# A change to a kernel

A Trainium2 kernel in Tile for eight cores. Each change is traced through the code before it is run; then its result is given, and at the end why.

## The inputs

From the reference program:

~~~python
D_MODEL = 1024
BATCH = 1
SEQ = 1024
DEPTH = 1
GRID_W = 64
CTX_LEN = 256
MIX_W = D_MODEL
GDN_W = MIX_W // 2
GDN_DK = 128
GDN_DV = 128
GDN_HEADS = GDN_W // GDN_DV
SSM_W = MIX_W - GDN_W
SSM_HEADDIM = 64
SSM_HEADS = SSM_W // SSM_HEADDIM
SSM_GROUPS = 2
SSM_STATE = 128
SHORT_CONV = 3
CHUNK = 64
D_FF = ((8 * D_MODEL // 3 + 127) // 128) * 128
FFN_CONV = 3
EPS = 1e-6
GDN_SPLITS = (GDN_HEADS * GDN_DK, GDN_HEADS * GDN_DK, GDN_HEADS * GDN_DV, GDN_W, 2 * GDN_HEADS, 2 * GDN_HEADS)
SSM_SPLITS = (SSM_W, SSM_W, SSM_GROUPS * SSM_STATE, SSM_GROUPS * SSM_STATE, 2 * SSM_HEADS)
IN_DIM = sum(GDN_SPLITS) + sum(SSM_SPLITS)
GDN_CONV_CH = 2 * GDN_HEADS * GDN_DK + GDN_HEADS * GDN_DV
SSM_CONV_CH = SSM_W + 2 * SSM_GROUPS * SSM_STATE
kernel_name = 'hybrid_gdn_ssd_convglu_dit'
~~~

The reference program's inputs, by name, type and shape, before any split over the cores:

~~~text
x: bfloat16 [1, 1024, 1024]
c: bfloat16 [1, 1024]
ctx: bfloat16 [1, 256, 1024]
c_ctx: bfloat16 [1024]
w_ada: bfloat16 [1, 1024, 6144]
b_ada: bfloat16 [1, 6144]
norm1_g: bfloat16 [1, 1024]
w_in: bfloat16 [1, 1024, 3616]
gdn_conv_w: bfloat16 [1, 3, 1536]
gdn_A_log: bfloat16 [1, 2, 4]
gdn_dt_bias: bfloat16 [1, 2, 4]
gdn_norm_g: bfloat16 [1, 128]
ssm_conv_w: bfloat16 [1, 3, 1024]
ssm_conv_b: bfloat16 [1, 1024]
ssm_A_log: bfloat16 [1, 2, 8]
ssm_dt_bias: bfloat16 [1, 2, 8]
ssm_D: bfloat16 [1, 8]
ssm_norm_g: bfloat16 [1, 512]
w_out: bfloat16 [1, 1024, 1024]
norm2_g: bfloat16 [1, 1024]
ffn_w_gate: bfloat16 [1, 1024, 2816]
ffn_w_up: bfloat16 [1, 1024, 2816]
ffn_conv_w: bfloat16 [1, 3, 3, 2816]
ffn_conv_b: bfloat16 [1, 2816]
ffn_w_down: bfloat16 [1, 2816, 1024]
final_norm_g: bfloat16 [1024]
~~~

## The kernel

This version passes the check below. Parts that the changes do not touch are left out, as marked.

~~~python
import numpy as np
import ml_dtypes
import concourse.bass as bass
from concourse import mybir
from concourse.replica_groups import get_cc_xor_peer_info
BF = mybir.dt.bfloat16
F32 = mybir.dt.float32
AF = mybir.ActivationFunctionType
OP = mybir.AluOpType
GROUPS = [list(range(8))]
EPS = 1e-6
FT = (128, 128, 96)
# ... lines 13 to 22 left out
def _tables():
# ... lines 24 to 38 left out
    cb = np.concatenate(cols, axis=1).astype(ml_dtypes.bfloat16)
# ... lines 40 to 44 left out
def kernel(tc, ins, outs):
    nc = tc.nc
    V, A, T, G, SY = nc.vector, nc.scalar, nc.tensor, nc.gpsimd, nc.sync
# ... lines 48 to 61 left out
    with ExitStack() as es:
        cp = es.enter_context(tc.tile_pool(name="cp", bufs=1))
        pp = es.enter_context(tc.tile_pool(name="pp", bufs=8, space=bass.MemoryType.PSUM))
        wp = es.enter_context(tc.tile_pool(name="wp", bufs=1))
        mid = ExitStack()
        mp = mid.enter_context(tc.tile_pool(name="mp", bufs=1))
        def ps(dt=F32):
            if dt == F32:
                return pp.tile([128, 512], F32, name="psf", tag="ps")
            return pp.tile([128, 1024], BF, name="psb", tag="ps")
        def ct(shape, dt, name):
            return cp.tile(shape, dt, name=name)
        def mm(o, l, r, start, stop):
            T.matmul(o, l, r, start=start, stop=stop, skip_group_check=True)
        cb = ct([128, cb_np.shape[1]], BF, "cb")
        I = cb[:, 0:128]
        J = cb[:, 128:256]
        LE = cb[:, 256:384]
        SU = cb[:, 384:512]
        ONES = cb[:, 512:640]
        NEG = cb[:, 640:1152]
        M1 = cb[:, 1152:1280]
        LM = [cb[:, 1280 + 64 * i:1344 + 64 * i] for i in range(6)]
        Pm = ct([128, 128], BF, "Pm")
        hm = ct([128, 2], F32, "hm")
# ... lines 87 to 93 stand in the diff
        cvs_t = mp.tile([128, 3880], BF, name="cvs_t")
        gsend = cvs_t[:, 0:40].rearrange("p (j f) -> p j f", j=2)
        cva = cvs_t[:, 40:3880].rearrange("p (c f) -> p c f", c=6)
        cvr = [mp.tile([128, 1960 - 40 * i], BF, name=f"cvr{i}") for i in range(2)]
        cvbs = [cvr[0][:, 40:1960].rearrange("p (c f) -> p c f", c=3), cvr[1][:].rearrange("p (c f) -> p c f", c=3)]
        small = ct([128, 10, 4], F32, "small")
        xown = ct([128, 1024], BF, "xown")
        recv_t = ct([128, 8, 256], BF, "recv_t")
        gz = ct([128, 1024], BF, "gz")
        g1r = ct([128, 1024], BF, "g1r")
        g2r = ct([128, 1024], BF, "g2r")
        fgr = ct([128, 1024], BF, "fgr")
        nh = ct([128, 16], F32, "nh")
        nA = ct([128, 3], F32, "nA")
        V.memset(nh[:], -0.5)
        wg = wp.tile([128, 8, 352], BF, name="wg")
        wu = wp.tile([128, 8, 352], BF, name="wu")
        wo = wp.tile([128, 8, 1024], BF, name="wo")
        def span(n):
            if n == 0:
                return 0, slice(0, 128)
            if n == 1:
                return 1, slice(512, 640)
            if n < 6:
                return 0, slice((n - 1) * 128, n * 128)
            return 1, slice((n - 6) * 128, (n - 5) * 128)
        def gate(t, src=None):
            src = mods[:, 0, 0:1] if src is None else src
            V.tensor_copy(out=t, in_=src[0:t.shape[0]])
        def to_partner(c_, dst, src, sem):
            for arm in tc.SwitchCoreId([mybir.EngineType.Pool], n=128):
                peer = get_cc_xor_peer_info(arm.logical, 1)
                c_.remote_dma(dst, src, remote_sem=sem, pid=peer.peer_pid, routing_id=peer.peer_routing_id, dma_engine_mask=peer.peer_dma_mask)
                c_.wait_inc(sem, bin(peer.peer_dma_mask).count("1"), acquire=[dst])
        def rsq(o, ss, n, scale):
            V.tensor_scalar(out=o, in0=ss, scalar1=scale, scalar2=EPS, op0=OP.mult, op1=OP.add)
            G.tensor_tensor(out=o, in0=o, in1=nh[0:o.shape[0], 0:n], op=OP.pow)
        pzs = ExitStack()
# ... lines 132 to 137 stand in the diff
            junk = pa.tile([128, 1024], BF, name="junk")
            junkv = pa.tile([128, 1024], BF, name="junkv")
            rc = pa.tile([22, 128], BF, name="rc")
            rowsa = pa.tile([21, 128], BF, name="rowsa")
            rowsb = pa.tile([21, 128], BF, name="rowsb")
            xhl = pa.tile([2, 1024], BF, name="xhl")
            hx = pa.tile([128, 8, 642], BF, name="hx")
            win = pa.tile([128, 8, 6, 128], BF, name="win")
            wblk = pa.tile([128, 8, 32], BF, name="wblk")
            gc = cp.tile([128, 56], BF, name="gc")
            warm = pa.tile([128, 1], F32, name="warm")
            V.memset(warm[:], 0.0)
            A.activation(warm[:], warm[:], AF.Silu)
            SY.dma_start(out=rc[0:8, :], in_=ins["c"][0, :].rearrange("(a b) -> a b", b=128))
            A.dma_start(out=cb[:, 0:256], in_=cb_d[:, 0:256])
            SY.dma_start(out=rc[8:16, :], in_=ins["c_ctx"][:].rearrange("(a b) -> a b", b=128))
            SY.dma_start(out=rc[16:22, :], in_=ins["b_ada"][0, :].rearrange("(a b) -> a b", b=128))
# ... lines 155 to 183 left out
            SY.dma_start(out=rowsb[18:19, :], in_=scb[:, bass.ds(h * 128, 128)])
            SY.dma_start(out=rowsb[19:21, :], in_=scb[:, 512:1024].rearrange("a (g c) -> (a g) c", g=2)[:, bass.ds(gq * 128, 128)])
            ccol = pa.tile([128, 16], BF, name="ccol")
            bcol = pa.tile([128, 6], F32, name="bcol")
            pt = ps(BF)
            T.transpose(pt[:, 0:22], rc[:, :], cb[0:22, 0:22])
            A.activation(ccol[:], pt[:, 0:16], AF.Silu)
            V.tensor_copy(out=bcol[:], in_=pt[:, 16:22])
            cc = ccol[:].rearrange("p (s k) -> p s k", s=2)
            pmod = ps()
            for m in range(6):
                for k in range(8):
                    mm(pmod[:, 2 * m:2 * m + 2], wada[:, k, m * 128:(m + 1) * 128], cc[:, :, k], k == 0, k == 7)
            mine = pa.tile([128, 6, 2], F32, name="mine")
            V.tensor_tensor(out=mine[:], in0=pmod[:, 0:12].rearrange("p (m c) -> p m c", c=2),
                            in1=bcol[:].unsqueeze(2).to_broadcast([128, 6, 2]), op=OP.add)
            with tc.collective(replica_groups=GROUPS, shared_outs=[mods[:]], sems=1) as c_:
# ... lines 201 to 206 stand in the diff
            SY.dma_start(out=cb[:, 256:], in_=cb_d[:, 256:])
            SY.dma_start(out=hm[:], in_=hm_d[:])
            SY.dma_start(out=xown[:], in_=ins["x"][0, bass.ds(pid * 128, 128), :])
# ... lines 210 to 217 stand in the diff
            ev = [0]
            def scale_in(o, i, sc, bi, on_act):
                if on_act:
                    A.activation(o, i, AF.Identity, bias=bi, scale=sc)
                else:
                    V.tensor_scalar(out=o, in0=i, scalar1=sc, scalar2=bi, op0=OP.mult, op1=OP.add)
            def sumsq(i, o, on_act):
                P = i.shape[0]
                if on_act:
                    A.activation(junk[0:P, :], i, AF.Square, accum_out=o)
                else:
                    V.scalar_tensor_tensor(out=junkv[0:P, :], in0=i, scalar=1.0, in1=i, op0=OP.mult, op1=OP.mult, accum_out=o)
# ... lines 230 to 238 left out
            pt = ps(BF)
# ... lines 240 to 276 left out
            pt = ps(BF)
            T.transpose(pt[:, 0:21], rowsb[:, :], cb[0:21, 0:21])
            V.tensor_copy(out=tcol[:], in_=pt[:, 0:21])
            dg = pa.tile([128, 18, 128], BF, name="dg")
            for g in (1, 0, 2, 3, 4, 5):
                for k in range(3):
                    V.tensor_scalar(out=dg[:, k * 6 + g, :], in0=I, scalar1=tcol[:, k * 6 + g:k * 6 + g + 1], scalar2=None, op0=OP.mult)
            V.scalar_tensor_tensor(out=AB[:, 4, :], in0=mod[:, 32:40, 0], scalar=1.0, in1=cols[:, 8:16], op0=OP.add, op1=OP.mult)
            V.tensor_copy(out=AB[:, 5, :], in_=mod[:, 24:32, 0])
            FULL = [(0, 321), (321, 642)]
            XONLY = [(129, 386), (386, 642)]
            us = {}
            def project(c):
# ... lines 290 to 296 stand in the diff
                        mm(pj[:, 0:b - a], win[:, k, c, :], hx[:, k, a:b], k == 0, k == 7)
                    m = min(max(a, 129), b)
                    if m > a:
                        V.tensor_copy(out=u[:, a + 1:m + 1], in_=pj[:, 0:m - a])
                    V.tensor_copy(out=u[:, m + 2:b + 2], in_=pj[:, m - a:b - a])
            def conv1(c):
                u = us[c]
                g = (1, 0, 2, 3, 4, 5)[c]
                for u0, L, t0 in ((0, 128, 0), (130, 512, 128)):
# ... lines 306 to 308 left out
                    for k in range(3):
                        mm(pj[:, 0:L], dg[:, k * 6 + g, :], u[:, u0 + k:u0 + k + L], k == 0, k == 2)
                    if c < 3:
                        A.activation(cva[:, c, t0:t0 + L], pj[:, 0:L], AF.Silu)
# ... lines 313 to 316 left out
            with tc.collective(replica_groups=GROUPS, shared_outs=[t[:] for t in cvr], sems=2, alternate_barrier_sems=True) as c_:
                def gates():
# ... lines 319 to 329 left out
                    V.tensor_tensor(out=z6[:], in0=pv[:, :, 0:6], in1=ga6[:, 1, :].unsqueeze(1).to_broadcast([128, 5, 6]), op=OP.add)
                    V.scalar_tensor_tensor(out=ab6[:], in0=z6[:], scalar=-1.0, in1=z6[:], op0=OP.mult, op1=OP.min)
                    A.activation(be2[:], pv[:, :, 6:8], AF.Exp, scale=-1.0)
                    A.activation(ab6[:], ab6[:], AF.Exp)
                    A.activation(nA[:], ga6[:, 0, 0:3], AF.Exp)
                    A.activation(ab6[:], ab6[:], AF.Ln, bias=1.0)
                    V.tensor_scalar(out=be2[:], in0=be2[:], scalar1=1.0, scalar2=None, op0=OP.add)
                    V.reciprocal(be2[:], be2[:])
                    V.scalar_tensor_tensor(out=sp6[:], in0=z6[:], scalar=0.0, in1=ab6[:], op0=OP.max, op1=OP.add)
# ... lines 339 to 341 left out
                    V.tensor_copy(out=sms[:, 4:0:-1, 3:4], in_=be2[:, 1:5, 1:2])
                    smv = sms[:].rearrange("p s c -> p (s c)")
                    V.tensor_copy(out=gsend[:, 0], in_=smv)
                    V.tensor_tensor(out=gsend[:, 1], in0=smv, in1=gsend[:, 0], op=OP.subtract)
                    V.tensor_copy(out=small[:, 0, 0:3], in_=sp6[:, 0, 0:3])
# ... lines 347 to 355 stand in the diff
                        conv1(c - 1)
# ... lines 357 to 391 stand in the diff
        send = mp.tile([128, 8, 256], BF, name="send")
        zr = pz.tile([128, 1024], BF, name="zr")
        with tc.tile_pool(name="pm", bufs=1) as pm:
            def mt(shape, dt, name):
                return pm.tile(shape, dt, name=name)
            kqx = [mt([128, 2, 640], BF, f"kq{i}") for i in range(2)]
# ... lines 398 to 406 stand in the diff
            V.tensor_copy(out=cvb[:, 0, :], in_=cvx(1, 2)[:, ::-1])
            def kqs(a, n):
                w, tk = span(n)
                return kqx[w][:, a, tk]
            def cvs(c, n):
# ... lines 412 to 419 left out
            for (w, a, t0, L) in jobs:
                sq = pm.tile([128, 512], BF, name="sq", tag="sq", bufs=2)
                src = cvx(w, a)[:, t0:t0 + L]
                V.tensor_tensor(out=sq[:, 0:L], in0=src, in1=src, op=OP.mult)
                pn = ps()
                mm(pn[:, 0:L], ONES, sq[:, 0:L], True, True)
                if w == 0:
                    rn = kqx[0][:, a, t0:t0 + L]
                else:
                    rn = pm.tile([128, 512], BF, name="rn", bufs=3)
                A.activation(rn[:, 0:L], pn[:, 0:L], AF.Ln, bias=epsc[:, 0:1])
                pns.append(rn)
            sp = small[:, :, 0:3]
# ... lines 433 to 455 stand in the diff
            V.tensor_tensor(out=bex[:], in0=be, in1=ec[:, 0, :, 0], op=OP.mult)
            for (w, a, t0, L), rn in zip(jobs, pns):
                A.activation(rn[:, 0:L], rn[:, 0:L], AF.Exp, scale=-0.5, bias=epsc[:, 1:2] if a else 0.0)
                o = kqx[w][:, a, 640 - t0 - L:640 - t0][:, ::-1] if w else kqx[w][:, a, t0:t0 + L]
                V.tensor_tensor(out=o, in0=cvx(w, a)[:, t0:t0 + L], in1=rn[:, 0:L], op=OP.mult)
            G.tensor_copy(out=cvb[:, 1, :], in_=cvx(1, 3)[:, ::-1])
            A.copy(cvb[:, 2, :], cvx(1, 4)[:, ::-1])
            dec = mt([128, 10, 4, 128], BF, "dec")
            er = mt([128, 8, 3, 128], BF, "er")
            rhs = mt([128, 10, 2, 128], BF, "rhs")
            kd = mt([128, 10, 128], BF, "kd")
            xdt = mt([128, 10, 128], BF, "xdt")
            xde = mt([128, 10, 128], BF, "xde")
            Bt = mt([128, 10, 128], BF, "Bt")
            Am = mt([128, 10, 128], BF, "Am")
            qkd = mt([128, 8, 128], BF, "qkd")
            cbd = mt([128, 8, 2, 128], BF, "cbd")
            qd = mt([128, 8, 128], BF, "qd")
            cd = mt([128, 8, 2, 128], BF, "cd")
            Tm = mt([128, 10, 128], BF, "Tm")
            Um = mt([128, 10, 128], BF, "Um")
            uw = mt([128, 10, 2, 128], BF, "uw")
            MT = mt([128, 10, 128], BF, "MT")
            Bn = mt([128, 10, 128], F32, "Bn")
            PT = mt([128, 8, 128], BF, "PT")
            def decay(n):
                pd = ps()
                if n < 2:
# ... lines 484 to 500 stand in the diff
                pv = pt[:, 0:512].rearrange("p (c f) -> p c f", c=4)
                for c, src in enumerate((kqs(0, n), cvs(2, n), cvs(3, n), cvs(4, n))):
                    T.transpose(pv[:, c, :], src, I)
                V.tensor_scalar(out=rhs[:, n, 0, :], in0=pv[:, 1, :], scalar1=be[:, n:n + 1], scalar2=None, op0=OP.mult)
                A.mul(rhs[:, n, 1, :], pv[:, 0, :], bex[:, n:n + 1])
                A.mul(kd[:, n, :], pv[:, 0, :], ec[:, 1, n, 0:1])
                V.tensor_tensor(out=xdt[:, n, :].rearrange("p (c f) -> p c f", c=2), in0=pv[:, 2, :].rearrange("p (c f) -> p c f", c=2),
                                in1=sp[:, n, 1:3].unsqueeze(2).to_broadcast([128, 2, 64]), op=OP.mult)
                G.tensor_tensor(out=xde[:, n, :].rearrange("p (c f) -> p c f", c=2), in0=xdt[:, n, :].rearrange("p (c f) -> p c f", c=2),
                                in1=ec[:, 1, n, 1:3].unsqueeze(2).to_broadcast([128, 2, 64]), op=OP.mult)
                A.copy(Bt[:, n, :], pv[:, 3, :])
            def scores(n):
                w, tk = span(n)
                pk = ps()
                if n < 2:
                    mm(pk[:, 0:128], kqs(0, n), kqs(0, n), True, True)
                else:
                    mm(pk[:, 0:256], kqs(0, n), kqx[w][:, :, tk], True, True)
                    mm(pk[:, 256:384], cvs(4, n), cvs(5, n), True, True)
                V.scalar_tensor_tensor(out=Am[:, n, :], in0=pk[:, 0:128], scalar=be[:, n:n + 1], in1=dec[:, n, 3, :], op0=OP.mult, op1=OP.mult)
                if n >= 2:
                    m = n - 2
                    V.tensor_tensor(out=qkd[:, m, :], in0=pk[:, 128:256], in1=dec[:, n, 0, :], op=OP.mult)
                    V.tensor_tensor(out=cbd[:, m], in0=pk[:, 256:384].unsqueeze(1).to_broadcast([128, 2, 128]), in1=dec[:, n, 1:3, :], op=OP.mult)
                    G.tensor_tensor(out=qd[:, m, :], in0=kqs(1, n), in1=er[:, m, 0, :], op=OP.mult)
                    G.tensor_tensor(out=cd[:, m], in0=cvs(5, n).unsqueeze(1).to_broadcast([128, 2, 128]), in1=er[:, m, 1:3, :], op=OP.mult)
            def half(ap, b, which):
                return ap.rearrange("p n (k two b) -> p n k two b", two=2, b=b)[:, :, :, which, :]
            def inv_base(sl):
                t1 = pm.tile([128, 5, 128], BF, name="t1", tag="sq", bufs=2)
                V.tensor_tensor(out=t1[:], in0=Am[:, sl, :], in1=M1.unsqueeze(1).to_broadcast([128, 5, 128]), op=OP.mult)
                V.tensor_tensor(out=Tm[:, sl, :], in0=I.unsqueeze(1).to_broadcast([128, 5, 128]), in1=t1[:], op=OP.subtract)
                pt = ps(BF)
# ... lines 534 to 540 stand in the diff
                    p = ps()
                    return p[:, 0:320].rearrange("p (n k b) -> p n k b", n=5, b=b)
                pz_ = bank()
                for i in range(5):
# ... lines 545 to 550 stand in the diff
                for i in range(5):
                    n = sl.start + i
                    mm(pu[:, i], Tm[:, n, :], half(Z[:, i:i + 1, :], b, 1)[:, 0], False, True)
                if b < 64:
                    pq = bank()
# ... lines 556 to 561 stand in the diff
                    V.tensor_tensor(out=tv, in0=tv, in1=pq, op=OP.add)
            def solve(n):
                pu = ps()
                mm(pu[:, 0:256], Um[:, n, :], rhs[:, n].rearrange("p c f -> p (c f)"), True, True)
                A.copy(uw[:, n].rearrange("p c f -> p (c f)"), pu[:, 0:256])
            def transition(n):
                pw = ps()
                mm(pw[:, 0:128], uw[:, n, 1, :], kd[:, n, :], True, True)
                mm(pw[:, 128:256], kd[:, n, :], uw[:, n, 0, :], True, True)
                if n >= 2:
                    mm(pw[:, 256:384], uw[:, n, 1, :], qkd[:, n - 2, :], True, True)
                V.tensor_scalar(out=MT[:, n, :], in0=pw[:, 0:128], scalar1=-1.0, scalar2=None, op0=OP.mult)
                A.copy(Bn[:, n, :], pw[:, 128:256])
                if n >= 2:
                    V.tensor_tensor(out=PT[:, n - 2, :], in0=qd[:, n - 2, :], in1=pw[:, 256:384], op=OP.subtract)
            Sf = [mt([128, 128], F32, f"Sf{i}") for i in range(2)]
# ... lines 578 to 581 left out
            def hstep(n):
                pH = ps()
                mm(pH[:, 0:128], Bt[:, n, :], xde[:, n, :], True, True)
                a, bq = Hf[n % 2], Hf[(n + 1) % 2]
                if n == 0:
                    V.tensor_copy(out=bq[:], in_=pH[:, 0:128])
                else:
                    for c in range(2):
                        cs = slice(c * 64, (c + 1) * 64)
                        V.scalar_tensor_tensor(out=bq[:, cs], in0=a[:, cs], scalar=ec[:, 2, n, 1 + c:2 + c], in1=pH[:, cs], op0=OP.mult, op1=OP.add)
                G.tensor_copy(out=Hb[n + 1][:], in_=bq[:])
# ... lines 593 to 618 left out
            def own_gate():
                V.tensor_tensor(out=dd[:], in0=gc[:, bass.ds(48 + h * 2, 2)], in1=hm[:], op=OP.mult)
                V.tensor_tensor(out=dd[:, 0:1], in0=dd[:, 0:1], in1=dd[:, 1:2], op=OP.add)
                V.tensor_scalar(out=dD[:], in0=I, scalar1=dd[:, 0:1], scalar2=None, op0=OP.mult)
                hxo = pz.tile([128, 8, 128], BF, name="hxo")
                xso = zr
                so = pz.tile([128, 2], F32, name="so")
                A.activation(xso[:], xown[:], AF.Square, accum_out=so[:, 0:1])
                rsq(so[:, 1:2], so[:, 0:1], 1, 1.0 / 1024)
                V.tensor_scalar(out=xso[:], in0=xown[:], scalar1=so[:, 1:2], scalar2=None, op0=OP.mult)
                pt = ps(BF)
                for k in range(8):
                    T.transpose(pt[:, k * 128:(k + 1) * 128], xso[:, k * 128:(k + 1) * 128], I)
                for k in range(8):
                    A.activation(hxo[:, k, :], pt[:, k * 128:(k + 1) * 128], AF.Identity, bias=AB[:, 1, k:k + 1], scale=AB[:, 0, k:k + 1])
                for hf in range(2):
                    pz_ = ps()
                    for k in range(8):
                        mm(pz_[:], hxo[:, k, :], wz[hf][:, k, :], k == 0, k == 7)
                    A.copy(zr[:, hf * 512:(hf + 1) * 512], pz_[:])
            g0, g1 = slice(0, 5), slice(5, 10)
            for n in range(5):
                decay(n)
                tokens(n)
# ... lines 643 to 667 stand in the diff
                    output(n - 3)
            for n in range(5, 10):
                transition(n)
            for n in range(5, 10):
# ... lines 672 to 675 left out
        with tc.collective(replica_groups=GROUPS, shared_outs=[recv_t[:]], sems=1) as c_:
            (rv,) = c_.sems
            inc = c_.remote_dma_broadcast_einops(recv_t[:], send[:], remote_sem=rv, rearrange="R p S f -> S p R f")
            c_.wait_inc(rv, inc, acquire=[recv_t[:]])
        A.activation(gz[:], zr[:], AF.Silu)
        pzs.close()
        mid.close()
        wdp = es.enter_context(tc.tile_pool(name="wdp", bufs=1))
        wd = [wdp.tile([128, 8, 1024], BF, name=f"wd{i}") for i in range(3)]
        with tc.tile_pool(name="pf", bufs=1) as pf:
            def ft(shape, dt, name, bufs=1):
                return pf.tile(shape, dt, name=name, bufs=bufs)
# ... lines 688 to 694 left out
            jk = ft([128, 1024], BF, "jk")
# ... lines 696 to 703 left out
            mix = ft([128, 1024], BF, "mix")
            og = ft([128, 512], F32, "og")
            V.tensor_tensor(out=og[:], in0=po[:], in1=gz[:, 0:512], op=OP.mult)
            V.tensor_tensor(out=mix[:, 0:512].rearrange("p (k f) -> p k f", k=4), in0=og[:].rearrange("p (k f) -> p k f", k=4),
                            in1=st[:, 0:4].unsqueeze(2).to_broadcast([128, 4, 128]), op=OP.mult)
            V.tensor_scalar(out=mix[:, 512:1024], in0=yg[:], scalar1=st[:, 4:5], scalar2=None, op0=OP.mult)
            pt = ps(BF)
            for k in range(8):
                T.transpose(pt[:, k * 128:(k + 1) * 128], mix[:, k * 128:(k + 1) * 128], I)
            mixT = ft([128, 8, 128], BF, "mixT")
            V.tensor_scalar(out=mixT[:, 0:4, :].rearrange("p k f -> p (k f)"), in0=pt[:, 0:512], scalar1=cols[:, 16:17], scalar2=None, op0=OP.mult)
            V.tensor_tensor(out=mixT[:, 4:8, :], in0=pt[:, 512:1024].rearrange("p (k f) -> p k f", k=4),
                            in1=cols[:, 17:21].unsqueeze(2).to_broadcast([128, 4, 128]), op=OP.mult)
            x1 = ft([128, 1024], F32, "x1")
            x1n = ft([128, 1024], BF, "x1n")
            s2 = ft([128, 4], F32, "s2")
# ... lines 720 to 738 stand in the diff
            for f in range(3):
                G.memset(gp[f][:], 0.0)
# ... lines 741 to 806 stand in the diff
                for r in range(8):
                    for hf in range(2):
                        mm(pw[hf][:], arecv[f][0:P, r, :], wd[f][0:P, r, hf * 512:(hf + 1) * 512], f == 0 and r == 0, f == 2 and r == 7)
            fin = [ft([128, 8, 256], BF, f"fin{i}") for i in range(4)]
            xo = ft([128, 1024], BF, "xo")
            with tc.collective(replica_groups=GROUPS, shared_outs=[t[:] for t in fin], sems=4) as c_:
                for hf in range(2):
                    hs = slice(hf * 512, (hf + 1) * 512)
                    V.tensor_tensor(out=og[:], in0=pw[hf][:], in1=g2r[:, hs], op=OP.mult)
                    V.tensor_tensor(out=x1[:, hs], in0=og[:], in1=x1[:, hs], op=OP.add)
                    A.activation(jk[:, hs], x1[:, hs], AF.Square, accum_out=s2[:, 2 + hf:3 + hf])
                V.tensor_tensor(out=s2[:, 2:3], in0=s2[:, 2:3], in1=s2[:, 3:4], op=OP.add)
                rsq(s2[:, 3:4], s2[:, 2:3], 1, 1.0 / 1024)
                for i in range(4):
                    cs = slice(i * 256, (i + 1) * 256)
                    V.scalar_tensor_tensor(out=xo[:, cs], in0=x1[:, cs], scalar=s2[:, 3:4], in1=fgr[:, cs], op0=OP.mult, op1=OP.mult)
                    inc = c_.remote_dma_broadcast_einops(fin[i][:], xo[:, cs], remote_sem=c_.sems[i], repeat="R p f -> S p R f")
                    c_.wait_inc(c_.sems[i], inc, acquire=[fin[i][:]])
# ... lines 825 to 828 left out
~~~

## The check

Each version is built for the chip and then run in the instruction-level simulator with its race detector on. The run must end, and the outputs must be finite and agree with the reference within bounds. A version can fail by a data race, a semaphore race, a deadlock, NaN or inf, wrong values, a read of memory that it has not written, or a refusal by the build. The simulator fills memory that was never written with NaN and refuses most reads of bytes that still belong to an earlier tile. Tile gives a tile its slot at its first write; tiles of one tag take their slots in the order in which the code first writes them, while other ready work may be reordered; a deadlock over slots is found when the kernel is built.

## Change 1, to the kernel above

~~~diff
--- before.py
+++ after.py
@@ -87,7 +87,7 @@
         cols = ct([128, 21], F32, "cols")
         tcol = ct([128, 21], F32, "tcol")
         fw = ct([128, 3, 10], F32, "fw")
-        d9 = ct([128, 27, 128], BF, "d9")
+        d9 = ct([128, 9, 128], BF, "d9")
         mods = ct([128, 8, 12], F32, "mods")
         mod = mods[:].rearrange("p r (m c) -> p (r m) c", c=2)
         AB = ct([128, 6, 8], F32, "AB")
@@ -132,6 +132,7 @@
         pz = pzs.enter_context(tc.tile_pool(name="pz", bufs=1))
         wz = [pz.tile([128, 8, 512], BF, name=f"wz{i}") for i in range(2)]
         rowsf = pz.tile([10, 352], BF, name="rowsf")
+        Zt = [pz.tile([128, 5, 128], BF, name=f"Zt{i}") for i in range(6)]
         with tc.tile_pool(name="pa", bufs=1) as pa:
             wada = pa.tile([128, 8, 768], BF, name="wada")
             xin = pa.tile([128, 5, 1024], BF, name="xin")
@@ -201,6 +202,8 @@
                 (recv,) = c_.sems
                 inc = c_.remote_dma_broadcast_einops(mods[:], mine[:].rearrange("p m c -> p (m c)"), remote_sem=recv, repeat="R p f -> S p R f")
                 c_.wait_inc(recv, inc, acquire=[mods[:]])
+            SY.dma_start(out=rowsf[0:9, :], in_=ins["ffn_conv_w"][0].rearrange("a b f -> (a b) f"))
+            SY.dma_start(out=rowsf[9:10, :], in_=ins["ffn_conv_b"][:, :])
             for i in range(2, 6):
                 gate(win[:, 0, i, 0:1], mine[:, 0, 0:1])
                 SY.dma_start(out=win[:, :, i, :], in_=wsrc[:, :, bass.ds(c0s[i], 128)])
@@ -210,8 +213,8 @@
             for i, z0 in enumerate((1536, 2064)):
                 gate(wz[i][:, 0, 0:1], mine[:, 0, 0:1])
                 SY.dma_start(out=wz[i][:], in_=wsrc[:, :, z0:z0 + 512])
-            SY.dma_start(out=rowsf[0:9, :], in_=ins["ffn_conv_w"][0].rearrange("a b f -> (a b) f"))
-            SY.dma_start(out=rowsf[9:10, :], in_=ins["ffn_conv_b"][:, :])
+            gate(wo[:, 0, 0:1])
+            SY.dma_start(out=wo[:], in_=ins["w_out"][0].rearrange("(k p) c -> p k c", p=128))
             ss = pa.tile([128, 5], F32, name="ss")
             rs = pa.tile([128, 5], F32, name="rs")
             sh = pa.tile([2, 2], F32, name="sh")
@@ -290,7 +293,7 @@
                 u = pa.tile([128, 644], BF, name="u", bufs=3)
                 us[c] = u
                 for c0 in (0, 130, 643):
-                    G.memset(u[:, c0:c0 + 1], 0.0)
+                    V.memset(u[:, c0:c0 + 1], 0.0)
                 for a, b in (XONLY if c in (1, 5) else FULL):
                     pj = ps()
                     for k in range(8):
@@ -347,9 +350,34 @@
                     V.tensor_copy(out=small[:, 2:6, 0:3], in_=sp6[:, 1:5, 0:3])
                     V.tensor_copy(out=small[:, 0, 3:4], in_=be2[:, 0, 0:1])
                     V.tensor_copy(out=small[:, 2:6, 3:4], in_=be2[:, 1:5, 0:1])
+                def tables(c):
+                    if c < 2:
+                        dst, m0 = ((g1r, 16), (g2r, 40))[c]
+                        dgm = pa.tile([128, 8, 128], BF, name="dgm", bufs=2)
+                        for k in range(8):
+                            V.tensor_scalar(out=dgm[:, k, :], in0=I, scalar1=mod[:, m0 + k, 0:1], scalar2=None, op0=OP.mult)
+                        for hf in range(2):
+                            pb = ps()
+                            mm(pb[:], ONES, dgm[:, 4 * hf:4 * hf + 4, :], True, True)
+                            A.copy(dst[:, hf * 512:(hf + 1) * 512], pb[:])
+                        if c == 0:
+                            for i in range(6):
+                                G.memset(Zt[i][:], 0.0)
+                            for k in range(8):
+                                G.tensor_tensor(out=wo[:, k, :], in0=wo[:, k, :], in1=g1r[:], op=OP.mult)
+                        else:
+                            pt = ps(BF)
+                            for f, P in enumerate(FT):
+                                T.transpose(pt[0:P, f * 10:f * 10 + 10], rowsf[:, f * 128:f * 128 + P], cb[0:10, 0:10])
+                            for f, P in enumerate(FT):
+                                V.tensor_copy(out=fw[0:P, f, :], in_=pt[0:P, f * 10:f * 10 + 10])
+                    elif c == 3:
+                        for t in range(9):
+                            V.tensor_scalar(out=d9[0:96, t, 0:96], in0=cb[0:96, 0:96], scalar1=fw[0:96, 2, t:t + 1], scalar2=None, op0=OP.mult)
                 for c in range(7):
                     if c < 6:
                         project(c)
+                    tables(c)
                     if c == 0:
                         gates()
                     if c > 0:
@@ -357,35 +385,15 @@
                     if c in (3, 6):
                         i = c // 3 - 1
                         to_partner(c_, cvr[i][:], cvs_t[:, 1960 * i:1960 + 1920 * i], c_.sems[i])
-            def tail_tables():
-                pt = ps(BF)
-                for f, P in enumerate(FT):
-                    T.transpose(pt[0:P, f * 10:f * 10 + 10], rowsf[:, f * 128:f * 128 + P], cb[0:10, 0:10])
-                for f, P in enumerate(FT):
-                    V.tensor_copy(out=fw[0:P, f, :], in_=pt[0:P, f * 10:f * 10 + 10])
-                for f, P in enumerate(FT):
-                    for t in range(9):
-                        V.tensor_scalar(out=d9[0:P, f * 9 + t, 0:P], in0=cb[0:P, 0:P], scalar1=fw[0:P, f, t:t + 1], scalar2=None, op0=OP.mult)
-                for (dst, m0) in ((g1r, 16), (g2r, 40)):
-                    dgm = pa.tile([128, 8, 128], BF, name="dgm", bufs=2)
-                    for k in range(8):
-                        V.tensor_scalar(out=dgm[:, k, :], in0=I, scalar1=mod[:, m0 + k, 0:1], scalar2=None, op0=OP.mult)
-                    for hf in range(2):
-                        pb = ps()
-                        mm(pb[:], ONES, dgm[:, 4 * hf:4 * hf + 4, :], True, True)
-                        A.copy(dst[:, hf * 512:(hf + 1) * 512], pb[:])
-            tail_tables()
             psm = ps()
             for j in range(2):
                 mm(psm[:, 0:20], J, cvr[0][:, 20 * j:20 * j + 20], j == 0, j == 1)
             V.tensor_copy(out=small[:, 1, :], in_=psm[:, 0:4])
             V.tensor_copy(out=small[:, 6:10, :].rearrange("p n c -> p (n c)"), in_=psm[:, 4:20])
-            gate(wo[:, 0, 0:1])
             gate(wg[:, 0, 0:1])
             gate(wu[:, 0, 0:1])
             gate(fgr[:, 0:1])
             SY.dma_start(out=fgr[:], in_=ins["final_norm_g"][:].partition_broadcast(128))
-            SY.dma_start(out=wo[:], in_=ins["w_out"][0].rearrange("(k p) c -> p k c", p=128))
             SY.dma_start(out=wg[:], in_=ins["ffn_w_gate"][0].rearrange("(k p) c -> p k c", p=128))
             SY.dma_start(out=wu[:], in_=ins["ffn_w_up"][0].rearrange("(k p) c -> p k c", p=128))
             dump("small", small[:])
@@ -398,9 +406,6 @@
             epsc = mt([128, 2], F32, "epsc")
             V.memset(epsc[:, 0:1], EPS)
             V.memset(epsc[:, 1:2], float(np.log(128.0 ** -0.5)))
-            Zt = [mt([128, 5, 128], BF, f"Zt{i}") for i in range(6)]
-            for i in range(6):
-                G.memset(Zt[i][:], 0.0)
             def cvx(w, c):
                 return cva[:, c] if w == 0 else cvbs[c // 3][:, c % 3]
             cvb = mt([128, 3, 640], BF, "cvb")
@@ -433,23 +438,18 @@
             be = small[:, :, 3]
             g3 = mt([128, 10, 3], F32, "g3")
             V.scalar_tensor_tensor(out=g3[:], in0=sp, scalar=-1.0, in1=nA[:].unsqueeze(1).to_broadcast([128, 10, 3]), op0=OP.mult, op1=OP.mult)
-            ghl = mt([128, 2, 10, 3], BF, "ghl")
-            V.tensor_copy(out=ghl[:, 0], in_=g3[:])
-            V.tensor_tensor(out=ghl[:, 1], in0=g3[:], in1=ghl[:, 0], op=OP.subtract)
+            gb = mt([128, 10, 3], BF, "gb")
+            V.tensor_copy(out=gb[:], in_=g3[:])
             pcol = ps()
             for i, m in enumerate((LE, SU, ONES)):
-                for j in range(2):
-                    mm(pcol[:, i * 30:(i + 1) * 30], m, ghl[:, j].rearrange("p n c -> p (n c)"), j == 0, j == 1)
-            X = mt([128, 2, 10, 3, 128], BF, "X")
-            for j in range(2):
-                eng = V
-                eng.tensor_tensor(out=X[:, j, 0:2, 0, :], in0=LE.unsqueeze(1).to_broadcast([128, 2, 128]),
-                                  in1=ghl[:, j, 0:2, 0:1].to_broadcast([128, 2, 128]), op=OP.mult)
-                for s in (2, 6):
-                    eng = G if j and s == 6 else V
-                    eng.tensor_tensor(out=X[:, j, s:s + 4].rearrange("p n c i -> p (n c) i"),
-                                      in0=LE.unsqueeze(1).to_broadcast([128, 12, 128]),
-                                      in1=ghl[:, j, s:s + 4].rearrange("p n c -> p (n c)").unsqueeze(2).to_broadcast([128, 12, 128]), op=OP.mult)
+                mm(pcol[:, i * 30:(i + 1) * 30], m, gb[:].rearrange("p n c -> p (n c)"), True, True)
+            X = mt([128, 10, 3, 128], BF, "X")
+            V.tensor_tensor(out=X[:, 0:2, 0, :], in0=LE.unsqueeze(1).to_broadcast([128, 2, 128]),
+                            in1=gb[:, 0:2, 0:1].to_broadcast([128, 2, 128]), op=OP.mult)
+            for eng, a, b in ((V, 2, 6), (G, 6, 10)):
+                eng.tensor_tensor(out=X[:, a:b].rearrange("p n c i -> p (n c) i"),
+                                  in0=LE.unsqueeze(1).to_broadcast([128, 12, 128]),
+                                  in1=gb[:, a:b].rearrange("p n c -> p (n c)").unsqueeze(2).to_broadcast([128, 12, 128]), op=OP.mult)
             ec = mt([128, 3, 10, 3], F32, "ec")
             A.activation(ec[:].rearrange("p a n c -> p (a n c)"), pcol[:, 0:90], AF.Exp)
             bex = mt([128, 10], F32, "bex")
@@ -484,17 +484,14 @@
                     mm(pd[:, 384:512], I, NEG[:, 384:512], True, False)
                 else:
                     mm(pd[:], I, NEG, True, False)
-                    for j in range(2):
-                        mm(pd[:, 0:384], SU, X[:, j, n].rearrange("p c i -> p (c i)"), False, False)
-                for j in range(2):
-                    mm(pd[:, 384:512], X[:, j, n, 0, :], SU, False, j == 1)
+                    mm(pd[:, 0:384], SU, X[:, n].rearrange("p c i -> p (c i)"), False, False)
+                mm(pd[:, 384:512], X[:, n, 0, :], SU, False, True)
                 if n < 2:
                     A.activation(dec[:, n, 3, :], pd[:, 384:512], AF.Exp)
                 else:
                     A.activation(dec[:, n].rearrange("p c i -> p (c i)"), pd[:], AF.Exp)
                     pr = ps()
-                    for j in range(2):
-                        mm(pr[:, 0:384], ONES, X[:, j, n].rearrange("p c i -> p (c i)"), j == 0, j == 1)
+                    mm(pr[:, 0:384], ONES, X[:, n].rearrange("p c i -> p (c i)"), True, True)
                     A.activation(er[:, n - 2].rearrange("p c i -> p (c i)"), pr[:, 0:384], AF.Exp)
             def tokens(n):
                 pt = ps(BF)
@@ -534,7 +531,7 @@
                 for i in range(5):
                     T.transpose(pt[:, i * 128:(i + 1) * 128], Tm[:, sl.start + i, :], I)
                 A.copy(Um[:, sl, :].rearrange("p n f -> p (n f)"), pt[:, 0:640])
-            def inv_level(sl, li):
+            def inv_level(sl, li, fill=()):
                 b = 2 << li
                 kb = 64 // b
                 def bank():
@@ -545,6 +542,8 @@
                     n = sl.start + i
                     mm(pz_[:, i], Am[:, n, :], half(Um[:, n:n + 1, :], b, 1)[:, 0], True, True)
                 Z = Zt[li]
+                if fill:
+                    fill[0]()
                 V.tensor_tensor(out=half(Z[:], b, 1), in0=pz_, in1=LM[li].rearrange("p (k b) -> p k b", b=b).unsqueeze(1).to_broadcast([128, 5, kb, b]), op=OP.mult)
                 pu = bank()
                 mm(pu, I, half(Um[:, sl, :], b, 1), True, False)
@@ -556,6 +555,8 @@
                     for i in range(5):
                         n = sl.start + i
                         mm(pq[:, i], Z[:, i, :], half(Tm[:, n:n + 1, :], b, 0)[:, 0], True, True)
+                if len(fill) > 1:
+                    fill[1]()
                 A.copy(half(Um[:, sl, :], b, 1), pu)
                 if b < 64:
                     tv = half(Tm[:, sl, :], b, 0)
@@ -643,25 +644,22 @@
                 scores(n)
             inv_base(g0)
             for n in range(5, 10):
-                inv_level(g0, n - 5)
-                decay(n)
-                tokens(n)
+                inv_level(g0, n - 5, (lambda: decay(n), lambda: tokens(n)))
                 scores(n)
-            inv_level(g0, 5)
-            inv_base(g1)
             for n in range(3):
                 hstep(n)
-            for i in range(6):
-                inv_level(g1, i)
+            inv_level(g0, 5, (lambda: inv_base(g1), own_gate))
+            def post_a(i):
                 if i < 5:
                     solve(i)
+                if i + 3 < 9:
+                    hstep(i + 3)
+            def post_b(i):
                 if i > 0:
                     transition(i - 1)
                     sstep(i - 1)
-                if i + 3 < 9:
-                    hstep(i + 3)
-                if i == 0:
-                    own_gate()
+            for i in range(6):
+                inv_level(g1, i, (lambda: post_a(i), lambda: post_b(i)))
             for n in range(5, 10):
                 solve(n)
                 if n < 8:
@@ -720,19 +718,19 @@
             pw = [ps(), ps()]
             for hf in range(2):
                 hs = slice(hf * 512, (hf + 1) * 512)
+                mm(pw[hf][:], I, xown[:, hs], True, False)
                 for k in range(8):
-                    mm(pw[hf][:], mixT[:, k, :], wo[:, k, hs], k == 0, k == 7)
-                V.tensor_tensor(out=x1[:, hs], in0=pw[hf][:], in1=g1r[:, hs], op=OP.mult)
-                V.tensor_tensor(out=x1[:, hs], in0=x1[:, hs], in1=xown[:, hs], op=OP.add)
-            A.activation(jk[:], x1[:], AF.Square, accum_out=s2[:, 0:1])
+                    mm(pw[hf][:], mixT[:, k, :], wo[:, k, hs], False, k == 7)
+                A.activation(jk[:, hs], pw[hf][:], AF.Square, accum_out=s2[:, 2 * hf:2 * hf + 1])
+            V.tensor_tensor(out=s2[:, 0:1], in0=s2[:, 0:1], in1=s2[:, 2:3], op=OP.add)
             rsq(s2[:, 1:2], s2[:, 0:1], 1, 1.0 / 1024)
-            V.tensor_scalar(out=x1n[:], in0=x1[:], scalar1=s2[:, 1:2], scalar2=None, op0=OP.mult)
+            V.tensor_scalar(out=x1n[:, 0:512], in0=pw[0][:], scalar1=s2[:, 1:2], scalar2=None, op0=OP.mult)
+            A.mul(x1n[:, 512:1024], pw[1][:], s2[:, 1:2])
             pt = ps(BF)
             for k in range(8):
                 T.transpose(pt[:, k * 128:(k + 1) * 128], x1n[:, k * 128:(k + 1) * 128], I)
             h2 = ft([128, 8, 128], BF, "h2")
-            t2 = ft([128, 8, 128], BF, "t2")
-            h2a = [ft([128, 8, 4, 128], BF, f"h2a{i}") for i in range(2)]
+            h2a = [ft([128, 8, 2, 128], BF, f"h2a{i}") for i in range(4)]
             gp = [ft([128, 18, 66], BF, f"gp{i}") for i in range(3)]
             asend = [ft([128, 8, 128], BF, f"asend{i}") for i in range(3)]
             arecv = [ft([128, 8, 128], BF, f"arecv{i}") for i in range(3)]
@@ -741,66 +739,89 @@
             G.memset(asend[2][96:128], 0.0)
             dump("mix", mix[:])
             dump("x1", x1[:])
-            with tc.collective(replica_groups=GROUPS, shared_outs=[h2a[0][:], h2a[1][:]], sems=2) as c_:
-                for i in range(2):
-                    ks = slice(4 * i, 4 * i + 4)
-                    V.tensor_tensor(out=t2[:, ks], in0=pt[:, i * 512:(i + 1) * 512].rearrange("p (k f) -> p k f", k=4),
-                                    in1=AB[:, 4, ks].unsqueeze(2).to_broadcast([128, 4, 128]), op=OP.mult)
-                    V.tensor_tensor(out=h2[:, ks], in0=t2[:, ks], in1=AB[:, 5, ks].unsqueeze(2).to_broadcast([128, 4, 128]), op=OP.add)
-                    inc = c_.remote_dma_broadcast_einops(h2a[i][:].rearrange("p r k f -> p r (k f)"), h2[:, ks].rearrange("p k f -> p (k f)"),
+            with tc.collective(replica_groups=GROUPS, shared_outs=[t[:] for t in h2a], sems=4) as c_:
+                for i in range(4):
+                    for k in (2 * i, 2 * i + 1):
+                        src = pt[:, k * 128:(k + 1) * 128]
+                        if k % 2:
+                            A.activation(h2[:, k, :], src, AF.Identity, bias=AB[:, 5, k:k + 1], scale=AB[:, 4, k:k + 1])
+                        else:
+                            V.tensor_scalar(out=h2[:, k, :], in0=src, scalar1=AB[:, 4, k:k + 1], scalar2=AB[:, 5, k:k + 1], op0=OP.mult, op1=OP.add)
+                    inc = c_.remote_dma_broadcast_einops(h2a[i][:].rearrange("p r k f -> p r (k f)"), h2[:, 2 * i:2 * i + 2].rearrange("p k f -> p (k f)"),
                                                          remote_sem=c_.sems[i], repeat="R p f -> S p R f")
                     c_.wait_inc(c_.sems[i], inc, acquire=[h2a[i][:]])
+            for hf in range(2):
+                V.tensor_copy(out=x1[:, hf * 512:(hf + 1) * 512], in_=pw[hf][:])
             wdv = ins["ffn_w_down"][0].rearrange("(r q) c -> q r c", q=352)
             for f, P in enumerate(FT):
-                V.tensor_copy(out=wd[f][:, 0, 0:1], in_=h2a[1][:, 0, 0, 0:1])
+                V.tensor_copy(out=wd[f][:, 0, 0:1], in_=h2a[3][:, 0, 0, 0:1])
                 SY.dma_start(out=wd[f][0:P], in_=wdv[f * 128:f * 128 + P])
             def proj(f, P, w, banks, k0, k1):
                 for k in range(k0, k1):
                     for hf in range(2):
                         mm(banks[hf][0:P, :].rearrange("p (r f) -> p r f", r=4), w[:, k, f * 128:f * 128 + P],
-                           h2a[k // 4][:, 4 * hf:4 * hf + 4, k % 4, :], k == 0, k == 7)
+                           h2a[k // 2][:, 4 * hf:4 * hf + 4, k % 2, :], k == 0, k == 7)
             def gate_out(f, P, banks):
                 for hf in range(2):
                     o = gp[f][0:P, 1 + 8 * hf:9 + 8 * hf, 1:65]
                     i = banks[hf][0:P, :].rearrange("p (r c) -> p r c", r=8)
-                    if hf:
-                        V.tensor_copy(out=o, in_=i)
-                    else:
-                        A.copy(o, i)
-            def conv(f, P, ubanks):
+                    A.copy(o, i)
+            ups = [ft([128, 2, 512], BF, f"ups{i}") for i in range(3)]
+            def up_out(f, P, banks):
+                for hf in range(2):
+                    A.copy(ups[f][0:P, hf, :], banks[hf][0:P, :])
+            def glu(f, P, hf, src):
+                sa = ft([128, 512], BF, "sa", bufs=2)
+                A.activation(sa[0:P], src, AF.Silu, bias=fw[0:P, f, 9:10])
+                V.tensor_tensor(out=asend[f][0:P, 4 * hf:4 * hf + 4, :].rearrange("p r f -> p (r f)"), in0=sa[0:P], in1=ups[f][0:P, hf, :], op=OP.mult)
+            def conv_pe(f, P):
                 for hf in range(2):
                     pc = ps()
                     for t in range(9):
                         dr, dc = t // 3, t % 3
-                        mm(pc[0:P, :].rearrange("p (r c) -> p r c", r=8), d9[0:P, f * 9 + t, 0:P],
+                        mm(pc[0:P, :].rearrange("p (r c) -> p r c", r=8), d9[0:P, t, 0:P],
                            gp[f][0:P, dr + 8 * hf:dr + 8 * hf + 8, dc:dc + 64], t == 0, t == 8)
-                    sa = ft([128, 512], BF, "sa", bufs=2)
-                    A.activation(sa[0:P], pc[0:P, :], AF.Silu, bias=fw[0:P, f, 9:10])
-                    V.tensor_tensor(out=asend[f][0:P, 4 * hf:4 * hf + 4, :].rearrange("p r f -> p (r f)"), in0=sa[0:P], in1=ubanks[hf][0:P, :], op=OP.mult)
+                    glu(f, P, hf, pc[0:P, :])
+            def conv_dve(f, P):
+                acc = ft([128, 16, 64], F32, "acc", bufs=2)
+                for t in range(9):
+                    dr, dc = t // 3, t % 3
+                    src = gp[f][0:P, dr:dr + 16, dc:dc + 64]
+                    if t == 0:
+                        V.tensor_scalar(out=acc[0:P], in0=src, scalar1=fw[0:P, f, 0:1], scalar2=None, op0=OP.mult)
+                    else:
+                        V.scalar_tensor_tensor(out=acc[0:P], in0=src, scalar=fw[0:P, f, t:t + 1], in1=acc[0:P], op0=OP.mult, op1=OP.add)
+                return acc
+            def glu_dve(f, P, acc):
+                for hf in range(2):
+                    glu(f, P, hf, acc[0:P, 8 * hf:8 * hf + 8, :].rearrange("p r c -> p (r c)"))
             with tc.collective(replica_groups=GROUPS, shared_outs=[a[:] for a in arecv], sems=3) as c_:
                 def exchange(f):
                     inc = c_.remote_dma_broadcast_einops(arecv[f][:], asend[f][:], remote_sem=c_.sems[f], rearrange="R p S f -> S p R f")
                     c_.wait_inc(c_.sems[f], inc, acquire=[arecv[f][:]])
                 pg, pu = [ps(), ps()], [ps(), ps()]
-                for k0 in (0, 4):
-                    proj(0, 128, wg, pg, k0, k0 + 4)
-                    proj(0, 128, wu, pu, k0, k0 + 4)
+                for k0 in range(0, 8, 2):
+                    proj(0, 128, wg, pg, k0, k0 + 2)
+                    proj(0, 128, wu, pu, k0, k0 + 2)
                 gate_out(0, 128, pg)
-                pg = [ps(), ps()]
+                up_out(0, 128, pu)
+                glu_dve(0, 128, conv_dve(0, 128))
+                exchange(0)
+                pg, pu = [ps(), ps()], [ps(), ps()]
                 proj(1, 128, wg, pg, 0, 8)
                 gate_out(1, 128, pg)
-                conv(0, 128, pu)
-                exchange(0)
-                pu = [ps(), ps()]
+                acc1 = conv_dve(1, 128)
+                pg2 = [ps(), ps()]
+                proj(2, 96, wg, pg2, 0, 8)
+                gate_out(2, 96, pg2)
                 proj(1, 128, wu, pu, 0, 8)
-                pg = [ps(), ps()]
-                proj(2, 96, wg, pg, 0, 8)
-                gate_out(2, 96, pg)
-                conv(1, 128, pu)
+                up_out(1, 128, pu)
+                glu_dve(1, 128, acc1)
                 exchange(1)
                 pu = [ps(), ps()]
                 proj(2, 96, wu, pu, 0, 8)
-                conv(2, 96, pu)
+                up_out(2, 96, pu)
+                conv_pe(2, 96)
                 exchange(2)
             pw = [ps(), ps()]
             for f, P in enumerate(FT):
~~~

### Trace

1. Hunks in order.
- `d9` shrinks from 27 to 9 blocks.
- `Zt` moves from `pm` to `pz`.
- The `rowsf` and `wo` DMAs are issued earlier on SY.
- The `u` column memsets move from G to V.
- `tables(c)` replaces `tail_tables()`; it scales `wo` by `g1r` and builds `d9` only for f=2.
- `ghl` (hi/lo) becomes a single bf16 `gb`, and `X` loses its j axis.
- `inv_level` takes `fill` callbacks, and the post phase is recast as fills.
- `w_out` accumulates onto `I @ xown` in `pw`; `x1` is copied out later.
- `h2a` becomes four tiles with four sems.
- `ups`, `conv_dve`, `conv_pe` and `glu` replace `conv`.

2. `d9`: who reads what? `tables(3)` writes `d9[0:96, t, 0:96]` for t=0..8 from `fw[0:96, 2, t:t+1]`. The only reader is `conv_pe(2, 96)` with `d9[0:P, t, 0:P]`, P=96. Blocks 0..8 exist, and nothing indexes `f * 9 + t` any more. `fw` is written in `tables(1)`, two trips earlier.

3. `rowsf` is a `pz` tile filled by two SY DMAs on rows 0..8 and 9. `tables(1)` transposes all 10 rows with `cb[0:10, 0:10]` into bf16 columns 0..29 of one bank. Both DMAs precede it in code, so the dependency is tracked. `fw[0:P, f, :]` gives columns 0..9, bias at 9.

4. `wo`: is it scaled exactly once, after its load and before its use? `gate(wo[:, 0, 0:1])` writes one column from `mods`, the DMA overwrites all of `wo`, and `tables(0)` runs `G.tensor_tensor(out=wo[:, k, :], in0=wo[:, k, :], in1=g1r[:])` for k=0..7. The old second DMA is deleted, so nothing restores unscaled weights. `g1r` is fully written by two `A.copy` calls before the product. Column c of `wo` meets column c of `g1r`, whose rows are identical because `ONES` sums the diagonal `dgm`. Operands are all SBUF, legal for G. G then waits for the `wo` DMA, which needs only `mods`; the Pool work for `to_partner` comes after, with no edge back.

5. `Zt` zeroing: `G.memset(Zt[i][:], 0.0)` happens in `tables(0)`, and `pz` closes only at `pzs.close()`, after all levels. `inv_level` writes only the odd halves of `Z`, so the even halves stay zero for both g0 and g1.

6. Space in the `pa` phase grows by 7680 − 4608 = 3072 bytes. Printed tiles there come to about 163,000 bytes of roughly 212,900. In the `pf` phase growth is `ups` 6144 plus `acc` 8192, less `t2` 2048 and 4608 of `d9`, about 7.7 KB. Printed tiles reach about 21.5 KB `cp`, 27.6 KB `wp`, 49.2 KB `wdp` and 87 KB `pf`, near 185,000. Lines 688 to 703 are left out, so that total is not complete, yet about 27 KB remains. The `pm` phase shrinks by at least the half of `X`.

7. `gb`/`X`: are all read parts written? `X[:, 0:2, 0, :]` is written, then slots 2..5 on V and 6..9 on G. `decay(0)` reads only `X[:, 0, 0, :]`; `decay(2)` and `decay(9)` read all three channels. Groups: n=0 opens `pd[:, 384:512]` with start and closes it with `SU`. n=9 opens all 512 columns, adds 0:384, then adds 384:512. No second start lands on an open group. `pcol` has three single start/stop matmuls in disjoint columns, and a later start clears bits, not data.
Precision: a bf16 gate has relative error up to 2^-9. An exponent sum of about 5 that still contributes shifts by at most about 0.01, and the rounding signs vary. All decays derive from the same `gb`, so they stay mutually consistent. Not excluded by a bound shown here, but small beside the other bf16 roundings.

8. Fills: does a lambda see the right index? `lambda: decay(n)` is called within the same trip, and the `n` inside `inv_level` is local to it. First trip, n=5: `inv_level(g0, 0)` writes `pz_`, runs `decay(5)`, reads `pz_`, writes `pu` and `pq`, runs `tokens(5)`, then evacuates. `scores(5)` follows and has its `dec`. Last trip n=9 is level 4. Then `inv_level(g0, 5, (inv_base(g1), own_gate))`: `Am` for 5..9 is ready, so `inv_base(g1)` is fed. For b=64 no `pq` is made and both uses are guarded by `if b < 64`.

9. Post trips: i=0 runs `solve(0)`, after the last `A.copy(half(Um...))` of g0, and `hstep(3)`, after `hstep(0..2)`. i=3 runs `solve(3)`, `hstep(6)`, `transition(2)`, `sstep(2)`. i=5 runs `hstep(8)`, `transition(4)` and `sstep(4)`, whose `solve(4)` ran at i=4. The order matches the removed loop.

10. Slots: could eight `ps` slots deadlock? The worst post trip holds `pz_`, the solve bank, `pH`, `pu`, `pq`, `pw` and the `sstep` tiles in lines left out. `pz_` and the solve and `pH` banks are evacuated by instructions coded before `transition`. Only `pu` and `pq` stay pinned across `fill[1]`, leaving six. With `own_gate`, `pu` is pinned and three tiles pass. No cycle appears.

11. `pw` at the tail: `mm(pw[hf][:], I, xown[:, hs], True, False)` then eight with start False, the last stopping. The value is xown + mix·(wo·g1r), the same as the old `x1`. Sums land in `s2` columns 0 and 2, are added into 0, and `rsq` writes 1. `s2[:, 2:4]` is rewritten only later. `pw` remains pinned until the copies to `x1`: two slots plus `pt` plus four for `pg`, `pu` is seven.

12. `dump("x1", x1[:])` now precedes the first write of `x1`. Does it read unwritten memory? The definition of `dump` is in left-out lines; the printed code does not show it issuing anything. This point stays open.

13. PSUM collisions: even k read `pt` on V, odd k on A, in one bank. The Trainium skill's PSUM page says two engines reading one bank and quadrant at once collide, reads included. Here all accesses are to one Tile tile, and same-bank pairs of two engines within a tensor get serialised. `x1n` splits over `pw[0]` and `pw[1]`, separate banks.

14. `h2a`: each is [128, 8, 2, 128], sent from a [128, 256] source, the shape `fin` uses with four sems. Each sem is waited on once with its own `inc`. `proj` reads `h2a[k // 2][:, 4hf:4hf+4, k % 2, :]`, so k=7 gives tile 3, half 1.

15. Convolution: `gp` slices for t=8 span rows 2..17 and columns 2..65 of [18, 66]. `acc` is fp32, started at t=0 and updated in place elementwise with `fw[0:P, f, t:t+1]`. Half hf takes rows 8hf..8hf+7, 512 tokens, matching `ups[f][0:P, hf, :]` and four `asend` groups. `up_out` precedes each `glu`. For f=1 the first writes run `pg`, `pg2`, `pu`: six slots, and the f=0 banks are freed by `A.copy`.

16. Weighing: no certain fault was found. The open points are the `dump` call ahead of `x1`, the coarser `gb`, and the unseen `pf` tiles. The riskiest new access is the in-place scaling of `wo`, closed by the single DMA coded before `tables(0)` and the removal of the later one. The forecast is that the version passes.

Verdict before the run: it passes the check (chance of passing: 85 in 100).

### Result

The version passed the check.

## Why change 1 passed

A near version read memory that it had not written, or went out of bounds:

~~~text
concourse.bass_interp.WorkerFailure: Worker process crashed during simulation: 1 (exit code 1), 2 (exit code 1), 3 (exit code 1), 4 (exit code 1), 5 (exit code 1), 6 (exit code 1), 7 (exit code 1)
Worker 1 raised RuntimeError: Attempt to read data for sbuf tensor ups1_2363 (id: 170) accessed memory that's potentially conflicting with
- Am_1364 (line 404, id: 102)
- qkd_1365 (line 404, id: 103)
~~~

From that version to this one:

~~~diff
--- before.py
+++ after.py
@@ -792,4 +792,6 @@
                     else:
                         V.scalar_tensor_tensor(out=acc[0:P], in0=src, scalar=fw[0:P, f, t:t + 1], in1=acc[0:P], op0=OP.mult, op1=OP.add)
+                return acc
+            def glu_dve(f, P, acc):
                 for hf in range(2):
                     glu(f, P, hf, acc[0:P, 8 * hf:8 * hf + 8, :].rearrange("p r c -> p (r c)"))
@@ -804,10 +806,10 @@
                 gate_out(0, 128, pg)
                 up_out(0, 128, pu)
-                conv_dve(0, 128)
+                glu_dve(0, 128, conv_dve(0, 128))
                 exchange(0)
                 pg, pu = [ps(), ps()], [ps(), ps()]
                 proj(1, 128, wg, pg, 0, 8)
                 gate_out(1, 128, pg)
-                conv_dve(1, 128)
+                acc1 = conv_dve(1, 128)
                 pg2 = [ps(), ps()]
                 proj(2, 96, wg, pg2, 0, 8)
@@ -815,4 +817,5 @@
                 proj(1, 128, wu, pu, 0, 8)
                 up_out(1, 128, pu)
+                glu_dve(1, 128, acc1)
                 exchange(1)
                 pu = [ps(), ps()]
~~~

The place most easily broken is the f=1 block of the tail. There `conv_dve(1, 128)` is coded before `proj(1, 128, wu, pu, 0, 8)` and `up_out(1, 128, pu)`, because only the gate banks are ready then. `glu` reads `ups[f][0:P, hf, :]`, and the only writer of `ups[1]` is `up_out(1, 128, pu)`.

In the near version the `glu` loop stood inside `conv_dve`. The call `conv_dve(1, 128)` therefore traced a read of `ups[1]` before any write of it. Tile gives a tile its bytes at its first write, so the read found bytes last used by `pm` tiles. The message says so: reading `ups1_2363` touched memory "potentially conflicting with" `Am_1364` and `qkd_1365`.

Here `conv_dve` ends in `return acc`, and `glu_dve(1, 128, acc1)` is coded after `up_out(1, 128, pu)`, so the read depends on that write. For f=0, `up_out(0, 128, pu)` precedes `conv_dve(0, 128)` in both versions, which fits the message naming only `ups1`. For f=2, `up_out(2, 96, pu)` precedes `conv_pe(2, 96)`. The deciding rule, a refused read of bytes still belonging to an earlier tile, comes from the check and the message.

On a chip. No chip run of this version is shown, and a pass in the simulator leaves that open.

The trace in hindsight. The forecast was right. Step 15 decided it: "`up_out` precedes each `glu`" holds for f=0, 1 and 2, though it did not single out f=1 as the risk.

Step 16 ranked the in-place scaling of `wo` as riskiest; the near run shows the `ups[1]` order was the sharper place.

Step 15 is incomplete in "the first writes run `pg`, `pg2`, `pu`: six slots": the second `pg` and `pu`, plus `pg2`, are six, but `pw` still fills two of the eight until its `x1` copies, so all eight can be held.

Step 9 is false in "The order matches the removed loop": that loop ran `hstep(i + 3)` after `transition(i - 1)` and `sstep(i - 1)`, and all of them after `inv_level(g1, i)`. Now `hstep` precedes `transition` and `sstep`, and the calls run inside the level; the pass shows that this order also holds.

Step 7 is false in "relative error up to 2^-9": bf16 has eight significant bits, so rounding to nearest can err by up to about 2^-8, and an exponent sum of about 5 can shift by about 0.02.

Steps 6, 10 and 12 rested on left-out lines; the result settles space, slots, `dump` and, within the check's bounds, the `gb` precision of step 7.

To carry over. When a convolution is hoisted above the projection that fills its second factor, check for each block f that every tile read inside the hoisted helper has its writer coded before that call.
